# A change to a kernel

A Trainium2 kernel in raw Bass. Each change is traced through the code before it is run; then its result is given, and at the end why.

## The inputs

From the reference program:

~~~python
D_MODEL = 2048
BATCH = 1
SEQ = 256
DEPTH = 2
CHUNK = 64
QBLOCK = 128
N_MEM = 256
EPS = 1e-6
NEG = -1e30
FOX_HEADS = 8
FOX_HEAD_DIM = 128
FOX_WIDTH = FOX_HEADS * FOX_HEAD_DIM
MLA_HEADS = 8
MLA_NOPE = 128
MLA_ROPE = 64
MLA_V = 128
MLA_Q_RANK = 512
MLA_KV_RANK = 256
MLA_WIDTH = MLA_HEADS * MLA_V
ROPE_THETA = 10000.0
GLA_HEADS = 4
GLA_KEY_WIDTH = D_MODEL // 2
GLA_VAL_WIDTH = D_MODEL
GLA_DV = GLA_VAL_WIDTH // GLA_HEADS
GLA_GATE_RANK = 16
GLA_TAU = 16.0
MEM_HEADS = 4
MEM_HEAD_DIM = 128
MEM_WIDTH = MEM_HEADS * MEM_HEAD_DIM
EVEN_SIZES = (FOX_WIDTH, FOX_WIDTH, FOX_WIDTH, FOX_HEADS, FOX_WIDTH,
              MLA_Q_RANK, MLA_KV_RANK, MLA_ROPE, MLA_WIDTH,
              MEM_WIDTH, MEM_WIDTH)
ODD_SIZES = (GLA_KEY_WIDTH, GLA_KEY_WIDTH, GLA_VAL_WIDTH, GLA_GATE_RANK, GLA_VAL_WIDTH,
             MEM_WIDTH, MEM_WIDTH)
EVEN_IN = sum(EVEN_SIZES)
ODD_IN = sum(ODD_SIZES)
EVEN_MIX = FOX_WIDTH + MLA_WIDTH + MEM_WIDTH
N_EVEN = (DEPTH + 1) // 2
~~~

The reference program's inputs, by name, type and shape:

~~~text
x: float32 [1, 256, 2048]
mem: float32 [1, 256, 2048]
positions: int32 [1, 256]
e_norm_w: float32 [1, 2048]
e_w_in: float32 [1, 2048, 6984]
e_fox_b_f: float32 [1, 8]
e_mla_q_norm_w: float32 [1, 512]
e_mla_w_uq: float32 [1, 512, 1536]
e_mla_kv_norm_w: float32 [1, 256]
e_mla_w_ukv: float32 [1, 256, 2048]
e_mem_norm_w: float32 [1, 2048]
e_w_mem_kv: float32 [1, 2048, 1024]
e_w_out: float32 [1, 2560, 2048]
o_norm_w: float32 [1, 2048]
o_w_in: float32 [1, 2048, 7184]
o_gla_w_a2: float32 [1, 16, 1024]
o_gla_b_a: float32 [1, 1024]
o_gla_norm_w: float32 [1, 512]
o_mem_norm_w: float32 [1, 2048]
o_w_mem_kv: float32 [1, 2048, 1024]
o_w_out: float32 [1, 2560, 2048]
final_norm_w: float32 [2048]
~~~

## The kernel

This version passes the check below. Parts that the changes do not touch are left out, as marked.

~~~python
from contextlib import ExitStack
import numpy as np
import concourse.bass as bass
from concourse import mybir
F32 = mybir.dt.float32
F32R = mybir.dt.float32r
BF16 = mybir.dt.bfloat16
I32 = mybir.dt.int32
ALU = mybir.AluOpType
ACT = mybir.ActivationFunctionType
AX = mybir.AxisListType
P = 128
D = 2048
SEQ = 256
TT = SEQ // P
EPS = 1e-6
NEG = -1e30
FOX_H, MLA_H, MEM_H, GLA_H = 8, 8, 4, 4
HD = 128
ROPE = 64
QRANK, KVRANK = 512, 256
MLA_Q, MLA_KV = HD + ROPE, 2 * HD
GLA_DK, GLA_DV = 256, 512
GRANK = 16
TAU = 16.0
CHUNK = 64
MEMW = MEM_H * HD
# ... lines 28 to 33 stand in the diff
E_FF = 3 * FOXW
E_FG = E_FF + FOX_H
E_CQ = E_FG + FOXW
E_CKV = E_CQ + QRANK
# ... lines 38 to 40 left out
O_GA = 2 * GLA_H * GLA_DK + GLA_H * GLA_DV
O_GG = O_GA + GRANK
O_MQ = O_GG + GLA_H * GLA_DV
# ... lines 44 to 54 stand in the diff
def plan_streams():
    full = [2 * c for c in range(8)]
# ... lines 57 to 74 stand in the diff
        Stream("uq", "e_mla_w_uq", [0, 2], [16, 18], pan(0, 3), 0, tr("cq", [0, 2])),
# ... lines 76 to 88 stand in the diff
        x.chunk0, x.panel0 = chunk, panel
        chunk += x.kc * x.n
        panel += x.n
    return s
STREAMS = plan_streams()
AT = {s.name: s for s in STREAMS}
CHUNKS = STREAMS[-1].chunk0 + STREAMS[-1].kc * STREAMS[-1].n
GATES = ("fg", "memg_e", "mg", "gg", "memg_o")
HEADS = ([("fox", h, 0) for h in range(FOX_H)] + [("mem", h, 0) for h in range(MEM_H)]
         + [("mla", h, 0) for h in range(MLA_H)] + [("mem", h, 1) for h in range(MEM_H)])
V_MEM0, V_MLA, V_MEM1 = FOX_H, FOX_H + MEM_H, FOX_H + MEM_H + MLA_H
NH = len(HEADS)
NORMS = ["mem", "x_e", "cq", "ckv", "x_o"] + [f"gla{i}" for i in range(GLA_H * TT)] + ["final"]
def plan_schedule():
    at = []
    def put(n, step, *arg):
        at.append((n, len(at), step, arg))
    def transposes(stage, js, first, per=2):
        for i, j in enumerate(js):
            put(first + i // per, "T", stage, j)
    def head(v, n, b=1, d=3, e=4):
        put(n, "A", v)
        put(n + b, "B", v)
# ... lines 112 to 118 stand in the diff
    put(c, "sq", "x_e")
    for j in range(16):
        put(c + j // 2, "S", "x_e", j)
# ... lines 122 to 136 stand in the diff
    transposes("mix_e", range(16, 20), c + 5)
    put(c + 3, "kr")
# ... lines 139 to 144 left out
    for i in range(4):
        last = c + 4 * i + 3
        put(last + (i < 3), "sq", "x_o", i)
        if i < 3:
# ... lines 149 to 171 stand in the diff
def plan_banks():
    tp, sc = {}, {}
    def tp_use(*key):
        tp[key] = len(tp)
# ... lines 176 to 183 stand in the diff
                tp_use("Ar", *arg)
        elif step == "B":
# ... lines 186 to 188 left out
        elif step in ("G0", "G1"):
# ... lines 190 to 194 left out
TP, SC = plan_banks()
# ... lines 196 to 200 left out
PANEL_OF = {s.chunk0 + s.kc * (i + 1) - 1: (s, i) for s in STREAMS for i in range(s.n)}
def lin(a, coef, q):
# ... lines 203 to 213 stand in the diff
        top = (nc.sbuf_base + 63) // 64 * 64
        def region(nbytes):
            nonlocal top
            at = top
            top += (nbytes + 63) // 64 * 64
            return at
        def place(name, shape, dt=F32, at=None):
            if at is None:
                at = region(int(np.prod(shape[1:])) * (2 if dt == BF16 else 4))
            return nc.alloc_sbuf_tensor_at(name, shape, dt, offset=at)
        xres = place("xres", [P, TT, D])
# ... lines 225 to 250 left out
        proj_at = region(32 * KB)
        proj = place("proj", [P, TT, 4096], F32, proj_at)
        mem_t = place("mem_t", [P, D // P, SEQ], F32, proj_at)
        mem_rows = place("mem_rows", [P, TT, D], F32, proj_at + 16 * KB)
        x_t = place("x_t", [P, D // P, SEQ], F32, proj_at + 16 * KB)
        mk = [place(f"mk{i}", [P, TT, MEMW], F32, region_1 + (16 + 20 * i) * KB) for i in range(2)]
        gain_row = place("gain_row", [P, D], F32, proj_at)
# ... lines 258 to 260 left out
        mv = [place(f"mv{i}", [P, TT, MEMW], F32, mv_at[i]) for i in range(2)]
# ... lines 262 to 268 stand in the diff
        c_pos = place("c_pos", [P, SEQ], F32R, c_at)
        c_neg = place("c_neg", [P, SEQ], F32R, c_at + KB)
        q_rot_t = [place(f"q_rot_t{i}", [P, SEQ], F32, c_at + KB * i) for i in range(2)]
        qk1 = [place(f"qk1_{i}", [P, SEQ], F32, c_at + KB * i) for i in range(2)]
        junk = place("junk", [P, PW], BF16)
        ident = place("ident", [P, P])
        ident_b = place("ident_b", [P, P], BF16)
        fox_mask = place("fox_mask", [P, P], BF16)
        mla_mask = place("mla_mask", [P, P], BF16)
        gla_mask = place("gla_mask", [P, CHUNK])
        gains = place("gains", [P, G_COLS])
        half_gla = place("half_gla", [P, GLA_DV // P])
        sel_f = place("sel_f", [P, FOX_H])
        sel = place("sel", [P, FOX_H], F32R)
        fbias = place("fbias", [FOX_H, 1])
        cos = place("cos", [P, TT, ROPE // 2])
        sin = place("sin", [P, TT, ROPE // 2])
        freq = place("freq", [P, ROPE // 2])
        pos_i = place("pos_i", [P, TT], I32)
        pos_f = place("pos_f", [P, TT])
        ssq = place("ssq", [P, len(NORMS), TT, 4])
        rms = place("rms", [P, len(NORMS), TT])
        rms_half = place("rms_half", [P, len(NORMS), TT])
        ntmp = place("ntmp", [P, TT, 4])
# ... lines 293 to 300 stand in the diff
        fz, fa, fs, fp = (place(f"fox_{n}", [FOX_H, SEQ], F32, s0 + 12 * KB + KB * i) for i, n in enumerate("zasp"))
        t_ang, t_n = (place(f"trig_{n}", [P, TT, ROPE // 2], F32, s0 + 18 * KB + KB * i)
# ... lines 303 to 309 stand in the diff
        reset = place("reset", [P, 2 * SEQ], BF16, s1 + 19 * KB)
        assert top <= nc.sbuf_usable_end, (top, nc.sbuf_usable_end)
        bank = [ctx.enter_context(nc.psum_tensor(f"bank{i}", [P, PW], F32)) for i in range(8)]
        acc = [bank[0:2], bank[2:4]]
# ... lines 314 to 317 left out
        def sem(name):
# ... lines 319 to 325 stand in the diff
        hi_ready, lo_ready = sem("hi_ready"), sem("lo_ready")
        chunk_used = sem("chunk_used")
        acc_free = [sem(f"acc_free{i}") for i in range(2)]
        tanh_ready = sem("tanh_ready")
        tp_ready = sem("tp_ready")
        tp_free = [sem(f"tp_free{i}") for i in range(2)]
        t_hi_ready = sem("t_hi_ready")
# ... lines 333 to 335 left out
        consts_ready, masks_ready, sel_ready = sem("consts_ready"), sem("masks_ready"), sem("sel_ready")
        sq_ready, rms_ready = sem("sq_ready"), sem("rms_ready")
        angle_ready, trig_ready = sem("angle_ready"), sem("trig_ready")
        rope_k_ready, rope_q_ready = sem("rope_k_ready"), sem("rope_q_ready")
        fox_abs_ready, fox_exp_ready, c_ready = sem("fox_abs_ready"), sem("fox_exp_ready"), sem("c_ready")
        gla_log_ready, gla_cum_ready, gla_exp_ready = (
            sem("gla_log_ready"), sem("gla_cum_ready"), sem("gla_exp_ready"))
        gla_end_ready, gla_decay_ready = sem("gla_end_ready"), sem("gla_decay_ready")
# ... lines 344 to 350 stand in the diff
            def link(ins):
                count[0] += 1
                ins.then_inc(s, 1)
                eng.wait_ge(s, count[0])
# ... lines 355 to 357 left out
        def wait_evac(eng, name, i=None):
            s = AT[name]
            m = s.panel0 + (s.n - 1 if i is None else i)
            eng.wait_ge(acc_free[m % 2], 2 * (m // 2) + 2)
# ... lines 362 to 396 left out
        def values(v, k):
            kind, h, layer = HEADS[v]
# ... lines 399 to 406 left out
            return {"fox": MIX_FOX, "mla": MIX_MLA, "mem": MIX_MEM}[kind] + h * HD
# ... lines 408 to 419 stand in the diff
            if s.name in ("mem_e", "mem_o"):
                layer = int(s.name == "mem_o")
                if i == 1:
# ... lines 423 to 433 stand in the diff
        def run_streams(eng, chunk, side_work, lag):
            def side(s, i, c, q):
                back = c - lag
                if q is None:
                    side_work(s.chunk0 + i * s.kc + back, None)
# ... lines 439 to 445 stand in the diff
                            side(s, i, c, q)
                        chunk(s, i, c, q)
                        if not lag:
# ... lines 449 to 458 stand in the diff
                        i += 1
            for n in range(CHUNKS - lag, CHUNKS + 1):
                side_work(n, None)
        def chunk_no(s, i, c, q):
# ... lines 463 to 490 stand in the diff
                        sp.dma_start(mem_rows[:, t, :],
                                     t_in["mem"][0, t * P:(t + 1) * P, :]).then_inc(mem_rows_in, 16)
                if n == 13:
                    sp.wait_ge(sq_ready, 1)
                    sp.dma_start(x_t[:, :, :], t_in["x_t"].rearrange("(k p) m -> p k m", p=P)).then_inc(x_t_in, 16)
# ... lines 496 to 502 stand in the diff
                    sp.wait_ge(gla_out_ready, GLA_H * TT)
# ... lines 504 to 513 stand in the diff
            g = nc.gpsimd
# ... lines 515 to 557 left out
            norm(3, 1, KVRANK)
# ... lines 559 to 565 stand in the diff
                                  proj[:, t, kc:kc + H2], proj[:, t, kc + H2:kc + ROPE],
# ... lines 567 to 586 left out
            for i in range(GLA_H * TT):
# ... lines 588 to 590 left out
                g.tensor_tensor(rms[:, k + i, 0:1], ntmp[:, 0, 2:3], rms[:, 4, i % TT:i % TT + 1],
                                ALU.mult).then_inc(rms_ready, 1)
            norm(len(NORMS) - 1, 4, D)
        @block.scalar
# ... lines 595 to 609 stand in the diff
                if n >= RING:
                    act.wait_ge(chunk_used, chunk_no(s, i, c, q) - RING + 1)
                a.activation(slot(hi, s, i, c), slot(raw, s, i, c), ACT.Copy).then_inc(hi_ready, 1)
# ... lines 613 to 661 left out
            def step_t(stage, j):
                u = TP["T", stage, j]
                act.wait_ge(tp_ready, u + 1)
                if stage == "mix_o" and j == 0:
                    act.wait_ge(sel_ready, 1)
                a.activation(act_hi[region_of(stage)][:, slot_of(stage, j), :], tp("T", stage, j)[:, 0:SEQ],
# ... lines 668 to 681 stand in the diff
                kind, h, _ = HEADS[v]
                scale = float((HD + ROPE) ** -0.5 if kind == "mla" else HD ** -0.5)
                if v >= 2:
                    act.wait_ge(score_ready, v - 1)
                act.wait_ge(tp_ready, TP["A", v] + 1)
# ... lines 687 to 693 left out
                if ("Ar", v) in TP:
# ... lines 695 to 697 left out
                    a.activation(q_rot_t[h // 2 % 2][:, :], tp("Ar", v)[:, 0:SEQ], ACT.Copy,
                                 scale=scale).then_inc(tp_free[TP["Ar", v] % 2], 1)
            def step_b(v):
# ... lines 701 to 704 left out
                elif v >= d:
                    act.wait_ge(tp_ready, TP["D", v - d] + 1)
                for t, c, n in spans(v):
# ... lines 708 to 716 stand in the diff
                if h:
# ... lines 718 to 732 left out
            def step_ge(h):
                u = TP["Ge", h]
                act.wait_ge(tp_ready, u + 1)
                a.activation(g_ke[:, :], tp("Ge", h)[:, 0:GLA_DK], ACT.Copy).then_inc(tp_free[u % 2], 1)
            def step_go(h, t):
                i = TT * h + t
                act.wait_ge(gla_out_ready, i + 1)
# ... lines 740 to 746 stand in the diff
                    move_out(*PANEL_OF[n], q)
# ... lines 748 to 751 left out
            for step, arg in BEFORE:
# ... lines 753 to 784 stand in the diff
                if n >= RING:
                    dve.wait_ge(chunk_used, chunk_no(s, i, c, q) - RING + 1)
                d.tensor_tensor(slot(lo, s, i, c), slot(raw, s, i, c), slot(hi, s, i, c).bitcast(F32),
                                ALU.subtract).then_inc(lo_ready, 1)
# ... lines 789 to 807 left out
                d.scalar_tensor_tensor(act_lo[r][:, at, :], tp("T", stage, j)[:, 0:SEQ], gain_of(stage, j),
                                       act_hi[r][:, at, :].bitcast(F32), ALU.mult,
                                       ALU.subtract).then_inc(tp_free[TP["T", stage, j] % 2], 1)
# ... lines 811 to 816 left out
            def step_mk(layer, i):
                u = TP["mk", layer, i]
                dve.wait_ge(tp_ready, u + 1)
                d.tensor_copy(mkt[layer][:, 2 * i:2 * i + 2, :].rearrange("p h m -> p (h m)"),
                              tp("mk", layer, i)[:, :]).then_inc(tp_free[u % 2], 1)
            def step_kr():
                u = TP["kr",]
# ... lines 824 to 830 stand in the diff
                                ALU.add).then_inc(tp_free[u % 2], 1)
# ... lines 832 to 837 stand in the diff
                link(d.tensor_tensor(fs[:, :], fs[:, :], fa[:, :], ALU.mult))
                link(d.tensor_tensor(fa[:, :], fs[:, :], fs[:, :], ALU.mult))
                link(d.tensor_scalar(fp[:, :], fa[:, :], 1.0 / 17, None, ALU.mult))
# ... lines 841 to 846 stand in the diff
                link(d.tensor_tensor_scan(fp[:, :], fa[:, :], fz[:, :], 0.0, ALU.mult, ALU.add))
                dve.wait_ge(masks_ready, 1)
                link(d.tensor_copy(c_pos[:, :], c_zero[:, :]))
                link(d.tensor_copy(c_pos[0:FOX_H, :], fp[:, :]))
                link(d.tensor_tensor(c_pos[32:32 + FOX_H, :], fp[:, :], c_pos[0:FOX_H, :].bitcast(F32),
                                     ALU.subtract))
                link(d.tensor_scalar(c_neg[:, :], c_pos[:, :].bitcast(F32), -1.0, None, ALU.mult))
                d.tensor_copy(ident_b[:, :], ident[:, :])
                d.tensor_copy(sel[:, :], sel_f[:, :]).then_inc(c_ready, 1)
            def step_b(v):
                dve.wait_ge(score_ready, v + 1)
                for t, c, n in spans(v):
                    last = d.tensor_reduce(neg_max[:, v, t:t + 1], sc("B", v)[:, c:c + n], AX.X, ALU.max,
                                           negate=True)
# ... lines 861 to 866 left out
                d.tensor_copy(pt_of(v)[:, 0:n], tp("D", v)[:, 0:n]).then_inc(tp_free[u % 2], 1)
# ... lines 868 to 878 left out
                    last = d.scalar_tensor_tensor(g, sc("B", v)[:, t * P:(t + 1) * P], rinv[:, v, t:t + 1], g,
                                                  ALU.mult, ALU.mult)
# ... lines 881 to 884 left out
                d.tensor_copy(ga_t[:, :], tp("gaT")[0:GRANK, 0:SEQ]).then_inc(tp_free[u % 2], 1)
# ... lines 886 to 905 left out
                d.scalar_tensor_tensor(g_qd[:, :], tp("Gq", h)[:, :], float(GLA_DK ** -0.5), g_ep[:, :],
                                       ALU.mult, ALU.mult).then_inc(tp_free[u % 2], 1)
# ... lines 908 to 918 left out
                link(d.tensor_tensor(g_a[:, :], tp("Gk", h)[:, :], g_a[:, :], ALU.mult))
# ... lines 920 to 925 left out
                d.tensor_tensor(g_en[:, :], tp("Gk", h)[:, :], g_en[:, :], ALU.mult).then_inc(tp_free[u % 2], 1)
# ... lines 927 to 933 left out
                d.tensor_copy(g_att[0:CHUNK, :, CHUNK:P], b[0:CHUNK, :, CHUNK:P]).then_inc(sc_free[SC["Ga", h] % 2], 1)
# ... lines 935 to 939 left out
            def step_go(h, t):
                i = TT * h + t
                k = NORMS.index("gla0") + i
                dve.wait_ge(rms_ready, k + 1)
                g = gate[1][:, t, h * GLA_DV:(h + 1) * GLA_DV]
                d.scalar_tensor_tensor(g, sc("Go", h, t)[:, :], rms[:, k, 0:1], g, ALU.mult,
                                       ALU.mult).then_inc(sc_free[SC["Go", h, t] % 2], 1)
# ... lines 947 to 954 stand in the diff
                    move_out(*PANEL_OF[n], q)
# ... lines 956 to 959 left out
            for step, arg in BEFORE:
                if step in steps:
                    steps[step](*arg)
# ... lines 963 to 972 stand in the diff
            pe.wait_ge(consts_ready, 1)
            def tr(dst, src):
                return nc.tensor.transpose(dst, src, ident[:, :])
# ... lines 976 to 985 left out
            def project(s, i, c, q):
                w = s.cols[i][1]
                m = s.panel0 + i
                if c == 0 and m >= 2:
                    pe.wait_ge(acc_free[m % 2], lin(2 * (m // 2), 2, q))
                if i == 0 and s.ready and q is None:
                    for key in s.ready(c):
                        if key in S_INDEX:
                            pe.wait_ge(staged_lo, S_INDEX[key] + 1)
# ... lines 995 to 1003 stand in the diff
                        xl = act_lo[s.act][:, k, t * P:(t + 1) * P]
# ... lines 1005 to 1009 left out
            def step_t(stage, j):
# ... lines 1011 to 1030 left out
            def step_mk(layer, i):
                b = take_tp("mk", layer, i)
                wait_evac(pe, "mem_o" if layer else "mem_e", 0)
                for h in range(2):
                    for t in range(TT):
# ... lines 1036 to 1046 stand in the diff
                pe.wait_ge(rope_k_ready, 1)
                for z in range(2):
# ... lines 1049 to 1052 left out
            def step_a(v):
                kind, h, layer = HEADS[v]
# ... lines 1055 to 1109 left out
            def step_e(v):
                wait_tp_free(pe, "D", v)
# ... lines 1112 to 1114 left out
                              start=(k == 0), stop=(i + 1 == len(bl) or bl[i + 1][0] != t))
# ... lines 1116 to 1124 stand in the diff
                wait_tp_free(pe, "gaT")
                pe.wait_ge(wa2_in, 16)
                for kk in range(2):
                    c = h * GLA_DK + kk * P
                    last = mm(b[:, kk * SEQ:(kk + 1) * SEQ], wa2[:, c:c + P], ga_t[:, :], start=True, stop=True)
# ... lines 1130 to 1137 stand in the diff
                        last = tr(b[:, kk * SEQ + t * P:kk * SEQ + (t + 1) * P], proj[:, t, c:c + P])
# ... lines 1139 to 1145 left out
            def step_ga(h):
# ... lines 1147 to 1156 left out
                last.then_inc(gla_att_ready, 1)
# ... lines 1158 to 1163 stand in the diff
                wait_tp_free(pe, "Ge", h)
# ... lines 1165 to 1168 left out
            def step_g1(h):
# ... lines 1170 to 1173 left out
                for kk in range(2):
                    wait_tp_free(pe, "Gs", h, kk)
# ... lines 1176 to 1182 stand in the diff
                     "G0": step_g0, "G1": step_g1}
# ... lines 1184 to 1192 left out
WEIGHTS = ["x", "mem", "e_w_in", "e_fox_b_f", "e_mla_w_uq", "e_mla_w_ukv", "e_w_mem_kv", "e_w_out",
           "o_w_in", "o_gla_w_a2", "o_w_mem_kv", "o_w_out", "final_norm_w"]
def kernel(**inputs):
    import concourse.bacc as bacc
    from concourse.bass_utils import run_bass_kernel_spmd
    arrays = {name: np.ascontiguousarray(inputs[name]) for name in WEIGHTS}
    def columns(name):
        return np.asarray(inputs[name])[0].reshape(-1, P).T
    arrays["gains"] = np.ascontiguousarray(np.concatenate([columns(n) for n in (
        "e_norm_w", "o_norm_w", "e_mem_norm_w", "o_mem_norm_w", "e_mla_q_norm_w", "e_mla_kv_norm_w",
        "o_gla_norm_w", "o_gla_b_a")], axis=1))
# ... lines 1204 to 1213 stand in the diff
    t_in = {name: nc.dram_tensor(f"in_{name}", a.shape, mybir.dt.from_np(a.dtype), kind="ExternalInput").ap()
# ... lines 1215 to 1219 left out
~~~

## The check

Each version is built for the chip and then run in the instruction-level simulator with its race detector on. The run must end, and the outputs must be finite and agree with the reference within bounds. A version can fail by a data race, a semaphore race, a deadlock, NaN or inf, wrong values, a read of memory that it has not written, or a refusal by the build. The simulator fills memory that was never written with NaN and refuses most reads of bytes that still belong to an earlier tile.

## Change 1, to the kernel above

~~~diff
--- before.py
+++ after.py
@@ -28,6 +28,9 @@
 FOXW = FOX_H * HD
 MIX = 2560
 MIX_KT = MIX // P
+CKVW = KVRANK + ROPE + FOX_H
+MQGA = MEMW + GRANK
+MEM_T_CUT = (0, 2, 4, 8, 12, 16)
 RING = 4
 LAG = 4
 PW = 512
@@ -44,11 +47,13 @@
 O_MEMG = O_MQ + MEMW
 G_E, G_O, G_EM, G_OM, G_CQ, G_CKV, G_GLA, G_BA = 0, 16, 32, 48, 64, 68, 70, 74
 G_COLS = 82
+KR_AT = 3 * FOXW + QRANK + KVRANK
+FF_AT = KR_AT + ROPE
+KR_SCRATCH = FF_AT + FOX_H
 MIX_FOX, MIX_MLA, MIX_MEM = 0, FOXW, 2 * FOXW
 class Stream:
-    def __init__(self, name, w, ktiles, slots, cols, act, ready=None, per=2):
+    def __init__(self, name, w, ktiles, slots, cols, act, ready=None):
         self.name, self.w, self.ktiles, self.slots, self.cols = name, w, ktiles, slots, cols
-        self.per = per
         self.act, self.ready = act, ready
         self.kc = len(ktiles)
         self.n = len(cols)
@@ -57,18 +62,16 @@
     pan = lambda c0, n: [(c0 + PW * i, PW) for i in range(n)]
     def tr(stage, js):
         return lambda c: [(stage, js[c]), (stage, js[c] + 1)]
-    def all_of(stage):
-        return lambda c: [(stage, j) for j in range(16)]
     out1 = [0, 2, 4, 6, 16, 18]
     out2 = [8, 10, 12, 14]
+    first_o = [16, 18, 0, 2, 4, 6, 8, 10]
     s = [
         Stream("mem_e", "e_w_mem_kv", full, full, pan(0, 2), 0, tr("mem_e", full)),
         Stream("mem_o", "o_w_mem_kv", full, full, pan(0, 2), 1, tr("mem_o", full)),
         Stream("fox", "e_w_in", full, full, pan(0, 6), 0, tr("x_e", full)),
-        Stream("ff", "e_ff_w", [0], [0], [(0, FOX_H)], 0, per=16),
         Stream("fg", "e_w_in", full, full, pan(E_FG, 2), 0),
         Stream("cq", "e_w_in", full, full, pan(E_CQ, 1), 0),
-        Stream("ckv", "e_w_in", full, full, [(E_CKV, KVRANK + ROPE)], 0),
+        Stream("ckv", "e_ckv_ff", full, full, [(0, CKVW)], 0),
         Stream("mq_e", "e_w_in", full, full, pan(E_MQ, 1), 0),
         Stream("memg_e", "e_w_in", full, full, pan(E_MEMG, 1), 0),
         Stream("mg", "e_w_in", full, full, pan(E_MG, 2), 0),
@@ -76,13 +79,12 @@
         Stream("ukv", "e_mla_w_ukv", [0], [12], pan(0, 4), 0, tr("ckv", [0])),
         Stream("out1_e", "e_w_out", out1, out1, pan(0, 4), 0, tr("mix_e", out1)),
         Stream("out2_e", "e_w_out", out2, out2, pan(0, 4), 0, tr("mix_e", out2)),
-        Stream("ga", "o_ga_w", [0], [0], [(0, GRANK)], 1, all_of("x_o"), per=16),
+        Stream("mq_o", "o_mq_ga", full, full, [(0, MQGA // 2), (MQGA // 2, MQGA // 2)], 1, tr("x_o", full)),
+        Stream("memg_o", "o_w_in", full, full, pan(O_MEMG, 1), 1),
         Stream("gqkv", "o_w_in", full, full, pan(0, 8), 1),
         Stream("gg", "o_w_in", full, full, pan(O_GG, 4), 1),
-        Stream("mq_o", "o_w_in", full, full, pan(O_MQ, 1), 1),
-        Stream("memg_o", "o_w_in", full, full, pan(O_MEMG, 1), 1),
-        Stream("out1_o", "o_w_out", full, full, pan(0, 4), 1, tr("mix_o", full)),
-        Stream("out2_o", "o_w_out", [16, 18], [16, 18], pan(0, 4), 1, tr("mix_o", [16, 18])),
+        Stream("out1_o", "o_w_out", first_o, first_o, pan(0, 4), 1, tr("mix_o", first_o)),
+        Stream("out2_o", "o_w_out", [12, 14], [12, 14], pan(0, 4), 1, tr("mix_o", [12, 14])),
     ]
     chunk = panel = 0
     for x in s:
@@ -112,7 +114,7 @@
         put(n + d, "D", v)
         put(n + e, "E", v)
     for j in range(16):
-        put(j // 2 - LAG - 1, "S", "mem_e", j)
+        put(j // 2 - LAG - (j < 2), "S", "mem_e", j)
         put(4 + j // 2, "S", "mem_o", j)
     put(3, "sq", "mem")
     c = AT["mem_o"].chunk0
@@ -122,15 +124,17 @@
     for i in range(2):
         put(c + 3 + i, "mk", 0, i)
         put(c + 12 + i, "mk", 1, i)
-    c = AT["fg"].chunk0
-    put(c + 5, "ffT")
+    put(AT["fg"].chunk0 + 2, "trig")
     c = AT["ckv"].chunk0
     put(c + 1, "sq", "cq")
     transposes("cq", range(4), c + 2)
     c = AT["mq_e"].chunk0
     put(c + 1, "sq", "ckv")
-    for v in range(FOX_H + MEM_H):
-        head(v, c - 1 + (5 * v + 1) // 2)
+    for i in range(3):
+        put(c + (0, 1, 2)[i], "ff", i)
+    head(0, c + 1, b=2)
+    for v in range(1, FOX_H + MEM_H):
+        head(v, c + 1 + (5 * v + 1) // 2)
     c = AT["uq"].chunk0
     transposes("ckv", range(2), c, 1)
     transposes("mix_e", range(8), c + 1)
@@ -149,23 +153,22 @@
             transposes("x_o", range(4 * i, 4 * i + 4), last + 1)
     for j in range(12, 16):
         put(last, "T", "x_o", j)
+    c = AT["memg_o"].chunk0
+    put(c + 1, "gaT")
+    for i in range(MEM_H):
+        head(V_MEM1 + i, c + 5 + 3 * i)
     c = AT["gqkv"].chunk0
-    put(c + 1, "gaT")
-    c = AT["gg"].chunk0
     for h in range(GLA_H):
-        n = c + 11 * h
+        n = c + 52 + 11 * h
         put(n, "Gz", h)
         for i, step in enumerate(("Gq", "Gk", "Ge", "Ga", "G0", "G1")):
             put(n + 4 + i, step, h)
+    transposes("mix_o", range(16, 20), AT["gg"].chunk0 + 8)
     c = AT["out1_o"].chunk0
-    for j in range(4):
-        put(c - 1, "T", "mix_o", j)
-    transposes("mix_o", range(4, 16), c)
-    for i in range(MEM_H):
-        head(V_MEM1 + i, c + 1 + 4 * i)
-    transposes("mix_o", range(16, 20), AT["out2_o"].chunk0 - 4)
+    transposes("mix_o", range(16), c - 1)
     for i in range(4):
-        put(AT["out2_o"].chunk0 + 2 * i + 2, "sq", "final", i)
+        put(AT["out2_o"].chunk0 + 2 * i + 1, "y", i)
+        put(AT["out2_o"].chunk0 + 2 * i + 1, "sq", "final", i)
     at.sort()
     return [(n, step, arg) for n, _, step, arg in at]
 SCHEDULE = plan_schedule()
@@ -176,8 +179,10 @@
     def sc_use(*key):
         sc[key] = len(sc)
     for _, step, arg in SCHEDULE:
-        if step in ("T", "mk", "ffT", "kr", "gaT", "Gz", "Gq", "Gk", "Ge", "D"):
+        if step in ("T", "mk", "kr", "gaT", "Gz", "Gq", "Gk", "Ge", "D"):
             tp_use(step, *arg)
+        elif step == "ff" and arg[0] == 0:
+            tp_use("ffT")
         elif step == "A":
             tp_use(step, *arg)
             if HEADS[arg[0]][0] == "mla" and HEADS[arg[0]][1] % 2 == 0:
@@ -203,11 +208,14 @@
     return a if q is None else q * coef + a
 def looped(s):
     if s.n < 6 or s.kc % 2:
-        return 0
-    pairs = (s.n - 1) // 2
-    first = s.chunk0 + s.kc
+        return 0, 0
+    begin = 1 if s.n == 6 else 2
+    pairs = (s.n - 2) // 2
+    if begin == 2:
+        pairs -= 1
+    first = s.chunk0 + begin * s.kc
     assert not [n for n in AFTER if first - LAG <= n < first + pairs * 2 * s.kc], s.name
-    return pairs
+    return begin, pairs
 def build(nc, t_in, out):
     with ExitStack() as ctx:
         KB = 1024
@@ -262,7 +270,7 @@
         wa2 = place("wa2", [GRANK, GLA_H * GLA_DK], F32, mk_at[0])
         p1 = place("p1", [P, 2 * SEQ], F32, mv_at[0])
         pt1 = place("pt1", [P, 2 * SEQ], F32, mv_at[0] + 2 * KB)
-        mq = place("mq", [P, TT, MEMW])
+        mq = place("mq", [P, TT, MQGA])
         th_at = region(4 * KB)
         th = [place(f"tanh{i}", [P, PW], F32, th_at + 2 * KB * i) for i in range(TT)]
         c_at = region(2 * KB)
@@ -293,8 +301,6 @@
         mhalf = place("mhalf", [P, TT])
         half_pi = place("half_pi", [P, 1])
         ones = place("ones", [P, 1])
-        ff = place("ff", [P, TT, FOX_H])
-        ga = place("ga", [P, TT, GRANK])
         neg_max = place("neg_max", [P, NH, TT])
         rsum = place("rsum", [P, NH, TT])
         rinv = place("rinv", [P, NH, TT])
@@ -303,7 +309,7 @@
                       for i, n in enumerate("an"))
         rope_a, rope_b = (place(f"rope_{n}", [P, MLA_H, ROPE // 2], F32, proj_at + 14 * KB + KB * i)
                           for i, n in enumerate("ab"))
-        kr_a, kr_b = (place(f"kr_{n}", [P, ROPE // 2], F32, proj_at + (4096 + 3904 + 64 * i) * 4)
+        kr_a, kr_b = (place(f"kr_{n}", [P, ROPE // 2], F32, proj_at + (4096 + KR_SCRATCH + 64 * i) * 4)
                       for i, n in enumerate("ab"))
         c_zero = place("c_zero", [P, SEQ], BF16, c_at + KB)
         ga_t = place("ga_t", [GRANK, SEQ], F32, c_at)
@@ -319,7 +325,7 @@
             return ctx.enter_context(nc.semaphore(name))
         mem_rows_in, x_in, small_in, wa2_in, row_in, out_done = map(
             sem, ("mem_rows_in", "x_in", "small_in", "wa2_in", "row_in", "out_done"))
-        mem_t_in = [sem(f"mem_t_in{i}") for i in range(4)]
+        mem_t_in = [sem(f"mem_t_in{i}") for i in range(len(MEM_T_CUT) - 1)]
         x_t_in = sem("x_t_in")
         staged_hi, staged_lo = sem("staged_hi"), sem("staged_lo")
         raw_in = [sem(f"raw_in{i}") for i in range(RING)]
@@ -344,7 +350,8 @@
         gla_q_ready, gla_ops_ready, gla_att_ready = (
             sem("gla_q_ready"), sem("gla_ops_ready"), sem("gla_att_ready"))
         gla_out_ready = sem("gla_out_ready")
-        final_ready = sem("final_ready")
+        y_ready, left_ready, right_ready = sem("y_ready"), sem("left_ready"), sem("right_ready")
+        gains_in = sem("gains_in")
         act_step, dve_step, pool_step = sem("act_step"), sem("dve_step"), sem("pool_step")
         def linker(eng, s):
             count = [0]
@@ -408,12 +415,12 @@
         gate_panels = [(s, i) for s in STREAMS if s.name in GATES for i in range(s.n)]
         gate_index = {(s.name, i): k for k, (s, i) in enumerate(gate_panels)}
         def gate_dst(s, i):
-            layer = 0 if s.chunk0 < AT["ga"].chunk0 else 1
+            layer = 0 if s.chunk0 < AT["mq_o"].chunk0 else 1
             c = {"fg": MIX_FOX, "mg": MIX_MLA, "memg_e": MIX_MEM, "gg": 0, "memg_o": MIX_MEM}[s.name] + i * PW
             return gate[layer][:, :, c:c + PW]
         def norm_of(s):
             return NORMS.index({"e_w_mem_kv": "mem", "o_w_mem_kv": "mem", "e_w_in": "x_e", "o_w_in": "x_o",
-                                "e_ff_w": "x_e", "o_ga_w": "x_o",
+                                "e_ckv_ff": "x_e", "o_mq_ga": "x_o",
                                 "e_mla_w_uq": "cq", "e_mla_w_ukv": "ckv"}[s.w])
         def copy_dst(s, i, t, q):
             w = s.cols[0][1]
@@ -423,11 +430,7 @@
                     return mv[layer][:, t, :]
                 return mk[layer][:, t, :]
             if s.name in ("mq_e", "mq_o"):
-                return mq[:, t, :]
-            if s.name == "ff":
-                return ff[:, t, :]
-            if s.name == "ga":
-                return ga[:, t, :]
+                return mq[:, t, i * w:(i + 1) * w]
             base = {"fox": 0, "gqkv": 0, "uq": 0, "ukv": MLA_H * MLA_Q, "cq": 3 * FOXW,
                     "ckv": 3 * FOXW + QRANK}[s.name]
             return proj[:, t, bass.ds(lin(base + i * PW, 2 * PW, q), w)]
@@ -439,7 +442,7 @@
                 elif back in (-1, s.kc - 1):
                     side_work(s.chunk0 + i * s.kc + back, q)
             for s in STREAMS:
-                pairs = looped(s)
+                begin, pairs = looped(s)
                 def panel(i, q):
                     for c in range(s.kc):
                         if lag:
@@ -449,10 +452,10 @@
                             side(s, i, c, q)
                 i = 0
                 while i < s.n:
-                    if i == 1 and pairs:
+                    if i == begin and pairs:
                         with eng.Fori(0, pairs) as q:
-                            panel(1, q)
-                            panel(2, q)
+                            panel(begin, q)
+                            panel(begin + 1, q)
                         i += 2 * pairs
                     else:
                         panel(i, None)
@@ -463,28 +466,26 @@
             return lin(s.chunk0 + i * s.kc + c, 2 * s.kc, q)
         def slot(ring, s, i, c):
             n, w = s.chunk0 + i * s.kc + c, s.cols[i][1]
-            return ring[:, n % RING, 0:s.per * w].rearrange("p (k n) -> p k n", k=s.per)
+            return ring[:, n % RING, 0:2 * w].rearrange("p (k n) -> p k n", k=2)
         block = ctx.enter_context(nc.Block())
         @block.sync
         def _(sp):
             def load_mem_t(i):
-                sp.dma_start(mem_t[:, 4 * i:4 * i + 4, :],
-                             t_in["mem_t"][4 * P * i:4 * P * (i + 1), :].rearrange("(k p) m -> p k m", p=P)
+                k0, k1 = MEM_T_CUT[i], MEM_T_CUT[i + 1]
+                sp.dma_start(mem_t[:, k0:k1, :],
+                             t_in["mem_t"][P * k0:P * k1, :].rearrange("(k p) m -> p k m", p=P)
                              ).then_inc(mem_t_in[i], 16)
             def load(s, i, c, q):
                 n = s.chunk0 + i * s.kc + c
                 if n >= RING:
                     sp.wait_ge(lo_ready, chunk_no(s, i, c, q) - RING + 1)
                 c0, w = s.cols[i]
-                if s.per == 2:
-                    kt = s.ktiles[c]
-                    src = t_in[s.w][0, kt * P:(kt + 2) * P, bass.ds(lin(c0, 2 * PW, q), w)]
-                    src = src.rearrange("(k p) n -> p k n", p=P)
-                else:
-                    src = t_in[s.w]
+                kt = s.ktiles[c]
+                src = t_in[s.w][0, kt * P:(kt + 2) * P, bass.ds(lin(c0, 2 * PW, q), w)]
+                src = src.rearrange("(k p) n -> p k n", p=P)
                 sp.dma_start(slot(raw, s, i, c), src).then_inc(raw_in[n % RING], 16)
             def side_work(n, q):
-                if 0 <= n < 3:
+                if 0 <= n < len(MEM_T_CUT) - 2:
                     load_mem_t(n + 1)
                 if n == 4:
                     for t in range(TT):
@@ -496,7 +497,7 @@
                 if n == 17:
                     for t in range(TT):
                         sp.dma_start(xres[:, t, :], t_in["x"][0, t * P:(t + 1) * P, :]).then_inc(x_in, 16)
-                if n == AT["ga"].chunk0 - 4:
+                if n == AT["mq_o"].chunk0:
                     sp.wait_ge(score_ready, V_MLA)
                     sp.dma_start(wa2[:, :], t_in["o_gla_w_a2"][0]).then_inc(wa2_in, 16)
                 if n == AT["out2_o"].chunk0 - 8:
@@ -504,10 +505,13 @@
                     sp.dma_start(gain_row[:, :], t_in["final_norm_w"].partition_broadcast(P)).then_inc(row_in, 16)
             load_mem_t(0)
             run_streams(sp, load, side_work, 0)
+            half = D // 2
             for t in range(TT):
-                sp.wait_ge(final_ready, t + 1)
-                sp.dma_start(out[0, t * P:(t + 1) * P, :], y[:, t, :]).then_inc(out_done, 16)
-            sp.wait_ge(out_done, 16 * TT)
+                for i, ready in enumerate((left_ready, right_ready)):
+                    sp.wait_ge(ready, t + 1)
+                    sp.dma_start(out[0, t * P:(t + 1) * P, i * half:(i + 1) * half],
+                                 y[:, t, i * half:(i + 1) * half]).then_inc(out_done, 16)
+            sp.wait_ge(out_done, 16 * 2 * TT)
         @block.gpsimd
         def _(pool):
             link = linker(pool, pool_step)
@@ -559,7 +563,7 @@
             pool.wait_ge(trig_ready, 1)
             link(g.memset(k_rot[:, :, :, :, :], 0.0))
             wait_evac(pool, "ckv")
-            kc = 3 * FOXW + QRANK + KVRANK
+            kc = KR_AT
             for t in range(TT):
                 for z in range(2):
                     last = rotate(k_rot[:, t, z, z, 0:H2], k_rot[:, t, z, z, H2:ROPE],
@@ -595,15 +599,16 @@
         def _(act):
             link = linker(act, act_step)
             a = nc.scalar
-            a.dma_start(gains[:, :], t_in["gains"]).then_inc(small_in, 16)
+            a.dma_start(gains[:, :], t_in["gains"]).then_inc(gains_in, 16)
             a.dma_start(pos_i[:, :], t_in["pos"]).then_inc(small_in, 16)
             a.dma_start(freq[:, :], t_in["freq"]).then_inc(small_in, 16)
             a.dma_start(fbias[:, :], t_in["e_fox_b_f"].rearrange("a h -> h a")).then_inc(small_in, 16)
-            act.wait_ge(angle_ready, 1)
-            act.wait_ge(consts_ready, 1)
-            a.activation(sin[:, :, :], t_ang[:, :, :], ACT.Sin)
-            a.activation(cos[:, :, :], t_n[:, :, :], ACT.Sin, bias=half_pi[:, 0:1],
-                         scale=-1.0).then_inc(trig_ready, 1)
+            def step_trig():
+                act.wait_ge(angle_ready, 1)
+                act.wait_ge(consts_ready, 1)
+                a.activation(sin[:, :, :], t_ang[:, :, :], ACT.Sin)
+                a.activation(cos[:, :, :], t_n[:, :, :], ACT.Sin, bias=half_pi[:, 0:1],
+                             scale=-1.0).then_inc(trig_ready, 1)
             def split_hi(s, i, c, q):
                 n = s.chunk0 + i * s.kc + c
                 act.wait_ge(raw_in[n % RING], lin(16 * (n // RING + 1), 16 * 2 * s.kc // RING, q))
@@ -668,14 +673,15 @@
                              ACT.Copy, scale=gain_of(stage, j)).then_inc(t_hi_ready, 1)
             def step_s(stage, j):
                 if S_INDEX[stage, j] == 0:
-                    act.wait_ge(small_in, 16 * 4)
+                    act.wait_ge(gains_in, 16)
                 src = mem_t
                 if stage == "x_e":
                     act.wait_ge(chunk_used, AT["mem_o"].chunk0)
                     act.wait_ge(x_t_in, 16)
                     src = x_t
                 else:
-                    act.wait_ge(mem_t_in[j // 4], 16)
+                    piece = max(i for i, k in enumerate(MEM_T_CUT) if k <= j)
+                    act.wait_ge(mem_t_in[piece], 16)
                 a.activation(act_hi[int(stage == "mem_o")][:, j, :], src[:, j, :], ACT.Copy,
                              scale=gain_of(stage, j)).then_inc(staged_hi, 1)
             def step_a(v):
@@ -708,9 +714,10 @@
                     last = a.activation(p_of(v)[:, c:c + n], sc("B", v)[:, c:c + n], ACT.Exp,
                                         bias=neg_max[:, v, t:t + 1], accum_out=rsum[:, v, t:t + 1])
                 last.then_inc(exp_ready, 1)
-            def step_ff():
-                act.wait_ge(fox_abs_ready, 1)
-                a.activation(fs[:, :], fa[:, :], ACT.Exp, scale=-1.0).then_inc(fox_exp_ready, 1)
+            def step_ff(part):
+                if part == 0:
+                    act.wait_ge(fox_abs_ready, 1)
+                    a.activation(fs[:, :], fa[:, :], ACT.Exp, scale=-1.0).then_inc(fox_exp_ready, 1)
             def step_gz(h):
                 u = TP["Gz", h]
                 act.wait_ge(tp_ready, u + 1)
@@ -740,7 +747,7 @@
                 act.wait_ge(sq_ready, NORMS.index("gla0") + i)
                 a.activation(junk[:, :], sc("Go", h, t)[:, :], ACT.Square,
                              accum_out=ssq[:, NORMS.index("gla0") + i, 0, 0:1]).then_inc(sq_ready, 1)
-            steps = {"T": step_t, "S": step_s, "A": step_a, "B": step_b, "ffT": step_ff, "Gz": step_gz,
+            steps = {"T": step_t, "S": step_s, "A": step_a, "B": step_b, "ff": step_ff, "trig": step_trig, "Gz": step_gz,
                      "Ge": step_ge, "sq": squares, "G0": lambda h: step_go(h, 0), "G1": lambda h: step_go(h, 1)}
             def side_work(n, q):
                 if n in PANEL_OF:
@@ -753,32 +760,40 @@
                 if step in steps:
                     steps[step](*arg)
             run_streams(act, split_hi, side_work, LAG)
+            k = len(NORMS) - 1
+            act.wait_ge(rms_ready, k + 1)
+            act.wait_ge(y_ready, D // PW)
+            for t in range(TT):
+                a.activation(y[:, t, D // 2:D], y[:, t, D // 2:D], ACT.Copy,
+                             scale=rms[:, k, t:t + 1]).then_inc(right_ready, 1)
         @block.vector
         def _(dve):
             link = linker(dve, dve_step)
             d = nc.vector
-            dve.wait_ge(small_in, 16 * 4)
-            link(d.tensor_copy(pos_f[:, :], pos_i[:, :]))
-            for t in range(TT):
-                last = d.tensor_scalar(t_ang[:, t, :], freq[:, :], pos_f[:, t:t + 1], None, ALU.mult)
-            link(last)
-            link(d.tensor_scalar(t_n[:, :, :], t_ang[:, :, :], float(1 / (2 * np.pi)), None, ALU.mult))
-            magic = float(1.5 * 2 ** 23)
-            link(d.tensor_scalar(t_n[:, :, :], t_n[:, :, :], magic, magic, ALU.add, ALU.subtract))
-            rest, parts = 2 * np.pi, []
-            for i in range(5):
-                grid = 2.0 ** (-3 - 6 * i)
-                part = np.floor(rest / grid) * grid if i < 4 else rest
-                parts.append(float(part))
-                rest -= part
-            for part in parts:
-                link(d.scalar_tensor_tensor(t_ang[:, :, :], t_n[:, :, :], -part, t_ang[:, :, :],
-                                            ALU.mult, ALU.add))
-            top_angle = 3.1415925
-            link(d.tensor_scalar(t_ang[:, :, :], t_ang[:, :, :], top_angle, -top_angle, ALU.min, ALU.max))
-            d.scalar_tensor_tensor(t_n[:, :, :], t_ang[:, :, :], -1.0, t_ang[:, :, :], ALU.mult,
-                                   ALU.max).then_inc(angle_ready, 1)
-            d.tensor_scalar(half_gla[:, :], gains[:, G_GLA:G_GLA + 4], 0.5, None, ALU.mult).then_inc(sel_ready, 1)
+            def step_trig():
+                dve.wait_ge(small_in, 16 * 3)
+                dve.wait_ge(gains_in, 16)
+                link(d.tensor_copy(pos_f[:, :], pos_i[:, :]))
+                for t in range(TT):
+                    last = d.tensor_scalar(t_ang[:, t, :], freq[:, :], pos_f[:, t:t + 1], None, ALU.mult)
+                link(last)
+                link(d.tensor_scalar(t_n[:, :, :], t_ang[:, :, :], float(1 / (2 * np.pi)), None, ALU.mult))
+                magic = float(1.5 * 2 ** 23)
+                link(d.tensor_scalar(t_n[:, :, :], t_n[:, :, :], magic, magic, ALU.add, ALU.subtract))
+                rest, parts = 2 * np.pi, []
+                for i in range(5):
+                    grid = 2.0 ** (-3 - 6 * i)
+                    part = np.floor(rest / grid) * grid if i < 4 else rest
+                    parts.append(float(part))
+                    rest -= part
+                for part in parts:
+                    link(d.scalar_tensor_tensor(t_ang[:, :, :], t_n[:, :, :], -part, t_ang[:, :, :],
+                                                ALU.mult, ALU.add))
+                top_angle = 3.1415925
+                link(d.tensor_scalar(t_ang[:, :, :], t_ang[:, :, :], top_angle, -top_angle, ALU.min, ALU.max))
+                d.scalar_tensor_tensor(t_n[:, :, :], t_ang[:, :, :], -1.0, t_ang[:, :, :], ALU.mult,
+                                       ALU.max).then_inc(angle_ready, 1)
+                d.tensor_scalar(half_gla[:, :], gains[:, G_GLA:G_GLA + 4], 0.5, None, ALU.mult).then_inc(sel_ready, 1)
             def split_lo(s, i, c, q):
                 n = s.chunk0 + i * s.kc + c
                 dve.wait_ge(hi_ready, chunk_no(s, i, c, q) + 1)
@@ -824,7 +839,7 @@
                 dve.wait_ge(tp_ready, u + 1)
                 d.tensor_copy(k_rot_t[:, :, :].rearrange("p z m -> p (z m)"),
                               tp("kr")[:, :]).then_inc(tp_free[u % 2], 1)
-            def step_ff():
+            def ff_abs():
                 u = TP["ffT",]
                 dve.wait_ge(tp_ready, u + 1)
                 d.tensor_scalar(fz[:, :], tp("ffT")[0:FOX_H, 0:SEQ], fbias[:, 0:1], None,
@@ -832,6 +847,7 @@
                 dve.wait_ge(tp_free[u % 2], u // 2 + 1)
                 d.scalar_tensor_tensor(fa[:, :], fz[:, :], -1.0, fz[:, :], ALU.mult,
                                        ALU.max).then_inc(fox_abs_ready, 1)
+            def ff_series():
                 dve.wait_ge(fox_exp_ready, 1)
                 link(d.tensor_scalar(fa[:, :], fs[:, :], 2.0, None, ALU.add))
                 link(d.reciprocal(fa[:, :], fa[:, :]))
@@ -841,6 +857,7 @@
                 for odd in range(15, 1, -2):
                     link(d.scalar_tensor_tensor(fp[:, :], fp[:, :], 1.0 / odd, fa[:, :], ALU.add, ALU.mult))
                 link(d.scalar_tensor_tensor(fp[:, :], fp[:, :], 1.0, fs[:, :], ALU.add, ALU.mult))
+            def ff_sum():
                 link(d.tensor_scalar(fz[:, :], fz[:, :], 0.0, None, ALU.min))
                 link(d.scalar_tensor_tensor(fz[:, :], fp[:, :], -2.0, fz[:, :], ALU.mult, ALU.add))
                 link(d.memset(fa[:, :], 1.0))
@@ -947,8 +964,15 @@
             def step_g0(h):
                 step_state(h)
                 step_go(h, 0)
-            steps = {"T": step_t, "S": step_s, "mk": step_mk, "kr": step_kr, "ffT": step_ff, "B": step_b, "D": step_d,
-                     "E": step_e, "gaT": step_ga_t, "Gz": step_gz, "Gq": step_gq, "Gk": step_gk, "Ga": step_ga,
+            def step_y(i):
+                cols = slice(i * PW, (i + 1) * PW)
+                wait_evac(dve, "out2_o", i)
+                dve.wait_ge(row_in, 16)
+                for t in range(TT):
+                    last = d.tensor_tensor(y[:, t, cols], xres[:, t, cols], gain_row[:, cols], ALU.mult)
+                last.then_inc(y_ready, 1)
+            steps = {"T": step_t, "S": step_s, "mk": step_mk, "kr": step_kr, "B": step_b, "D": step_d,
+                     "ff": lambda i: (ff_abs, ff_series, ff_sum)[i](), "trig": step_trig, "y": step_y, "E": step_e, "gaT": step_ga_t, "Gz": step_gz, "Gq": step_gq, "Gk": step_gk, "Ga": step_ga,
                      "G0": step_g0, "G1": lambda h: step_go(h, 1)}
             def side_work(n, q):
                 if n in PANEL_OF:
@@ -963,10 +987,10 @@
             run_streams(dve, split_lo, side_work, LAG)
             k = len(NORMS) - 1
             dve.wait_ge(rms_ready, k + 1)
-            dve.wait_ge(row_in, 16)
+            dve.wait_ge(y_ready, D // PW)
             for t in range(TT):
-                d.scalar_tensor_tensor(y[:, t, :], xres[:, t, :], rms[:, k, t:t + 1], gain_row[:, :], ALU.mult,
-                                       ALU.mult).then_inc(final_ready, 1)
+                d.tensor_scalar(y[:, t, 0:D // 2], y[:, t, 0:D // 2], rms[:, k, t:t + 1], None,
+                                ALU.mult).then_inc(left_ready, 1)
         @block.tensor
         def _(pe):
             mm = nc.tensor.matmul
@@ -995,9 +1019,9 @@
                         else:
                             wait_tp_free(pe, "T", *key)
                 pe.wait_ge(lo_ready, chunk_no(s, i, c, q) + 1)
-                for j in range(s.per):
+                for j in range(2):
                     k = s.slots[c] + j
-                    first, end = (c == 0 and j == 0), (c == s.kc - 1 and j == s.per - 1)
+                    first, end = (c == 0 and j == 0), (c == s.kc - 1 and j == 2 - 1)
                     wh, wl = slot(hi, s, i, c)[:, j, :], slot(lo, s, i, c)[:, j, :]
                     for t in range(TT):
                         xh = act_hi[s.act][:, k, t * P:(t + 1) * P]
@@ -1036,11 +1060,13 @@
                         c = (2 * i + h) * HD
                         last = tr(b[:, h * SEQ + t * P:h * SEQ + (t + 1) * P], mk[layer][:, t, c:c + HD])
                 last.then_inc(tp_ready, 1)
-            def step_ff():
+            def step_ff(part):
+                if part:
+                    return
                 b = take_tp("ffT")
-                wait_evac(pe, "ff")
+                wait_evac(pe, "ckv")
                 for t in range(TT):
-                    last = tr(b[0:FOX_H, t * P:(t + 1) * P], ff[:, t, :])
+                    last = tr(b[0:FOX_H, t * P:(t + 1) * P], proj[:, t, FF_AT:FF_AT + FOX_H])
                 last.then_inc(tp_ready, 1)
             def step_kr():
                 b = take_tp("kr")
@@ -1116,9 +1142,9 @@
                 last.then_inc(out_ready, 1)
             def step_ga_t():
                 b = take_tp("gaT")
-                wait_evac(pe, "ga")
+                wait_evac(pe, "mq_o")
                 for t in range(TT):
-                    last = tr(b[0:GRANK, t * P:(t + 1) * P], ga[:, t, :])
+                    last = tr(b[0:GRANK, t * P:(t + 1) * P], mq[:, t, MEMW:MQGA])
                 last.then_inc(tp_ready, 1)
             def step_gz(h):
                 b = take_tp("Gz", h)
@@ -1130,8 +1156,8 @@
                 last.then_inc(tp_ready, 1)
             def step_gqk(step, h, base):
                 b = take_tp(step, h)
-                wait_evac(pe, "gqkv")
-                wait_evac(pe, "gqkv", 6)
+                wait_evac(pe, "gqkv", 2)
+                wait_evac(pe, "gqkv", 3)
                 for kk in range(2):
                     for t in range(TT):
                         c = base + h * GLA_DK + kk * P
@@ -1158,6 +1184,8 @@
             def step_g0(h):
                 at = 2 * GLA_H * GLA_DK + h * GLA_DV
                 b = take_sc("Go", h, 0)
+                wait_evac(pe, "gqkv", 6)
+                wait_evac(pe, "gqkv", 7)
                 pe.wait_ge(sc_free[SC["Ga", h] % 2], SC["Ga", h] // 2 + 1)
                 mm(b[:, :], g_att[:, 0, :], proj[:, 0, at:at + GLA_DV], start=True,
                    stop=True).then_inc(gla_out_ready, 1)
@@ -1176,7 +1204,7 @@
                     last = mm(b[:, :], g_qs[:, kk * P:(kk + 1) * P], g_st[:, kk, :], start=False,
                               stop=(kk == 1))
                 last.then_inc(gla_out_ready, 1)
-            steps = {"T": step_t, "mk": step_mk, "ffT": step_ff, "kr": step_kr, "A": step_a, "B": step_b,
+            steps = {"T": step_t, "mk": step_mk, "ff": step_ff, "kr": step_kr, "A": step_a, "B": step_b,
                      "D": step_d, "E": step_e, "gaT": step_ga_t, "Gz": step_gz,
                      "Gq": lambda h: step_gqk("Gq", h, 0),
                      "Gk": lambda h: step_gqk("Gk", h, GLA_H * GLA_DK), "Ge": step_ge, "Ga": step_ga,
@@ -1204,10 +1232,10 @@
     arrays["pos"] = np.ascontiguousarray(np.asarray(inputs["positions"]).reshape(TT, P).T)
     arrays["x_t"] = np.ascontiguousarray(arrays["x"][0].T)
     arrays["mem_t"] = np.ascontiguousarray(arrays["mem"][0].T)
-    def narrow(w, c, n):
-        return np.ascontiguousarray(w[0][:, c:c + n].reshape(D // P, P, n).transpose(1, 0, 2))
-    arrays["e_ff_w"] = narrow(arrays["e_w_in"], E_FF, FOX_H)
-    arrays["o_ga_w"] = narrow(arrays["o_w_in"], O_GA, GRANK)
+    def packed(name, *cols):
+        return np.ascontiguousarray(np.concatenate([arrays[name][:, :, c:c + n] for c, n in cols], axis=2))
+    arrays["e_ckv_ff"] = packed("e_w_in", (E_CKV, KVRANK + ROPE), (E_FF, FOX_H))
+    arrays["o_mq_ga"] = packed("o_w_in", (O_MQ, MEMW), (O_GA, GRANK))
     f = np.float32(1.0) / (np.float32(10000.0) ** (np.arange(0, ROPE, 2, dtype=np.float32) / np.float32(ROPE)))
     arrays["freq"] = np.ascontiguousarray(np.broadcast_to(f.astype(np.float32), (P, ROPE // 2)))
     nc = bacc.Bacc("TRN2", target_bir_lowering=False, num_devices=1)
~~~

### Trace

1. Hunks in order.
- Constants: `CKVW` = 256+64+8 = 328, `MQGA` = 528, `MEM_T_CUT`, `KR_AT` = 3840, `FF_AT` = 3904, `KR_SCRATCH` = 3912.
- `Stream` loses `per`. Streams `ff` and `ga` merge into `ckv` (328 columns) and `mq_o` (two panels of 264). `mq_o` and `memg_o` move before `gqkv`; out1_o and out2_o get new k tiles.
- Schedule: S earlier, `trig` at fg+2, ff in three parts, mem heads of layer 1 at memg_o+5, Gz at gqkv+52, gaT at memg_o+1, mix_o transposes, `y`.
- Bank plan: `ffT` is keyed on ff part 0. `looped` returns begin and pairs.
- Buffers: mq widened, `ff` and `ga` removed, kr scratch shifted.
- Semaphores: five mem_t_in, y_ready, left_ready, right_ready, gains_in.
- Copy destinations, SP loads and the output in four DMAs.
- Act and DVE: trig becomes a step, ff is split, the last scaling is halved between them.
- PE: ff and ga transposes read proj and mq; gqkv waits are split into (2,3) and (6,7). Host packs two weights.

2. Gains. One DMA increments `gains_in`, three increment `small_in`; Act waits 16 on the first, DVE 48 on the second plus 16 on gains. Each wait is for the full total. fbias is read in `ff_abs`, after DVE's step_trig at fg+2, so its load is covered. A wait on small_in in left-out Pool code cannot be seen.

3. mem_t pieces. Cuts 0,2,4,8,12,16 give pieces 0..4; piece 0 is loaded first, then n = 0..3 load 1..4 (`0 <= n < 4`). Act's j=2 picks piece 1, j=15 piece 4. Chunk 4 waits lo_ready >= 1, which needs only pieces issued earlier. S for j=2,3 sits at n=-3, run at c=1 before that chunk. No stall.

4. Loop of gqkv. n=8: begin = 2, pairs = 3-1 = 2, so panels 2..5 loop, and 6 and 7 unroll. In the loop, at c=3, back = -1: panel 2 of trip 0 evacuates panel 1 with q=0, trip 1 evacuates panel 1+2 = 3. After the loop, panel 6 at c=3 takes n = chunk0+47, panel 5. The barred range is gqkv+12 to gqkv+47. Last head: A at memg_o+14, E at memg_o+18 = gqkv+10. First Gz at gqkv+52. The assertion holds. fox keeps begin 1, pairs 2.

5. Does PE read mq before both panels are evacuated? Head 2 reads columns 256..383, across the 264 boundary. `wait_evac(pe, "mq_o")` names panel 1 only, whose parity differs from panel 0, but Act evacuates both panels in order, so the wait covers panel 0 too. Besides, memg_o is panel m+2, and its chunk 0 waits `acc_free[m % 2]` for panel m on PE before any head at memg_o+5. Panel 0 is therefore covered by project's own wait. gaT reads columns 512:528, all in panel 1 (264..527), and waits for it.

6. ckv and ff. The slot needs 2*328 = 656 of 1024 elements, the bank 328 of 512. Evacuation writes proj columns 3584..3911, so FF_AT 3904:3912 is written before step_ff's `wait_evac(pe, "ckv")`. kr_a starts at column 3912 of t=1, kr_b at 3976, ending 4008 < 4096. rope_b covers columns 3840..4095 of t=0 and thus the ff columns, but only for the uq rotation, after ff has been transposed at mq_e. No clash.

7. ff order. Act's exp waits fox_abs_ready, set in part 0 on DVE; series at c+1 waits fox_exp_ready; sum at c+2. Head 0 has A at c+1 and B at c+3, so c_ready is scheduled before B. No cycle appears.

8. gaT and its buffer. `ga_t = place("ga_t", [GRANK, SEQ], F32, c_at)` occupies bytes c_at..c_at+1023 on partitions 0..15. Two other tensors lie there: `c_pos` and `q_rot_t[0]`, both finished by layer 1, and `qk1 = [place(f"qk1_{i}", [P, SEQ], F32, c_at + KB * i) ...]`. So the lifetime of ga_t must not cross use of qk1_0. Who uses qk1? Its selector is left out (lines 362 to 396). fox needs c_pos and c_neg at exactly these bytes and MLA needs q_rot_t there, so neither can be its user. p1 and pt1 beside it lie on mv[0], which is free only after layer 0's mem heads, so the suffix 1 means the layer. That leaves the four mem heads of layer 1, v = 20..23, two buffers.

9. The lifetimes before the change: gaT at gqkv+1, all four Gz inside gg (last at gg+33 of a 48-chunk stretch), heads at out1_o+1 and later. ga_t was dead before qk1 was born.
After the change: gaT at memg_o+1; A of heads 20..23 at memg_o+5, +8, +11, +14; Gz at gqkv+52, +63, +74, +85 (gqkv = memg_o+8). ga_t is written first, then step_a of Act copies queries to qk1, then `mm(b[...], wa2[:, c:c + P], ga_t[:, :], ...)` reads the same bytes.

10. Is it a race or wrong data? DVE's ga_t copy runs at lag 4, before its split of chunk memg_o+5. PE waits `lo_ready` for that chunk before A of head 20 (also memg_o+5), and Act waits tp_ready of that A. The Trainium skill states that VectorE and ScalarE queues are strict FIFO, so the chain from ga_t's write to Act's write looks ordered. Gz on PE comes long after it has consumed Act's queries. Both accesses are ordered, only in the wrong lifetime. The bytes are written and finite: partitions 0..15 of qk1_0, holding queries scaled by 128**-0.5, in place of the 16 gate ranks. wa2 then yields wrong gate logits for all four GLA heads, and decays and outputs change. Log-sigmoid over 16 keeps them finite.

11. Remaining places. wa2 is loaded at mq_o.chunk0 after score_ready 12, early enough for Gz. mix_o transposes 16..19 at gg+8 follow E at gqkv+10; slots 16..19 do not touch x_o's 0..15. first_o needs j = 16..19 before out1_o and j = 0,1 at out1_o-1; met. Final: y panels are written after wait_evac and row_in; Act and DVE scale disjoint halves after y_ready 4; SP waits each half. Whether y, whose placement is left out, overlaps what out2_o still reads cannot be seen.

12. Weighing. The pointed fault is ga_t held across the heads that use qk1 at c_at, resting on the inferred selector. It would strike on every schedule, with ordered accesses and finite contents, so the comparison should reject it. A race report on those bytes is the second possibility. Other places closed on printed lines. Forecast: the run should end, with wrong GLA outputs.

Verdict before the run: it gives wrong values (chance of passing: 14 in 100).

### Result

The version read memory that it had not written, or went out of bounds.

~~~text
RuntimeError: Attempt to read data for sbuf tensor ga_t_140 (id: 97) accessed memory that's potentially conflicting with
  - qk1_0_101 (line 231, 
~~~

## Trying a fix

Step 9 already names the fault: a read of `ga_t_140` meets `qk1_0_101`, its neighbour at `c_at`; the message is cut after "line 231,". This repair puts the `ga_t` write after head 22's scores and before the first `Gz`. Moving `gaT` needs no extra SBUF.

~~~diff
--- before.py
+++ after.py
@@ -155,8 +155,8 @@
         put(last, "T", "x_o", j)
     c = AT["memg_o"].chunk0
-    put(c + 1, "gaT")
     for i in range(MEM_H):
         head(V_MEM1 + i, c + 5 + 3 * i)
     c = AT["gqkv"].chunk0
+    put(c + 11, "gaT")
     for h in range(GLA_H):
         n = c + 52 + 11 * h
~~~

The last head ends at gqkv+10, so `gaT` at gqkv+11 follows every use of `qk1_0`, and `tp_ready` orders the copy behind them; `Gz` starts at gqkv+52. The looped range starts at gqkv+12, so the assertion holds. Columns 512:528 of `mq` stay untouched meanwhile. Bank numbers follow the schedule. The main risk is a second fault behind this one, such as the left-out placement of `y` or waits of the moved heads. Chance of passing: 77 in 100.

The patched version deadlocked.

~~~text
DeadlockException: Deadlock detected!
simulate(): machine quiescent with 20 timeline(s) still parked — deadlock:
  core 0 I-1180: parked on SemWait { wait: SyncWait { sync_type: semaphore, id: 137, ant_name: Some("sq_ready"), wait_mode: sem_ge_imm, wait_value: Some(6), wait_reg: None }, receive_overhead_ns: 35 }
  core 0 I-1182: parked on DeviceAcquire { device: Engine { engine: Pool, component: WAIT_STAGE }, role: OTHER, parts: DeviceParts { mask: 65535, mode: 0 } }
  core 0 I-1184: parked on DeviceAcquire { device: Engine { engine: Pool, component: WAIT_STAGE }, role: OTHER, parts: DeviceParts { mask: 65535, mode: 0 } }
  core 0 I-1186: parked on DeviceAcquire { device: Engine { engine: Pool, component: WAIT_STAGE }, role: OTHER, parts: DeviceParts { mask: 65535, mode: 0 } }
[cut]
~~~

### A second try, on top of the first

The read of `ga_t` no longer fails; a deadlock behind it shows. Pool waits for `sq_ready` 6, likely the squares of `gla0`; the message is cut. With `c + 52`, `G0` of head 0 stands at gqkv+60, where PE waits for panel 7, whose chunks 56..63 PE itself has yet to run. The same line has a second slip: DVE's `step_go` multiplies gate columns of gg panel h, which ends at gqkv+71+8h, while `G0` stands at gqkv+60+11h, earlier for all heads. A weaker wait would leave that, so the schedule must move: `c + 64 + 9 * h` puts `G0` at 72, 81, 90, 99. The last `G1`, at 100, precedes transposes 12 and 13 at out1_o+5 = 101.

~~~diff
--- before.py
+++ after.py
@@ -160,5 +160,5 @@
     put(c + 11, "gaT")
     for h in range(GLA_H):
-        n = c + 52 + 11 * h
+        n = c + 64 + 9 * h
         put(n, "Gz", h)
         for i, step in enumerate(("Gq", "Gk", "Ge", "Ga", "G0", "G1")):
~~~

Panel 7 ends at 63 and each gg panel ends before its head's `G0`, so both slips close. `Gz` of the next head shares a chunk with `G1` of the last one and sorts after it. Head h feeds `mix_o` tiles 4h..4h+3, transposed later than its `G1`. Head 3 now overlaps out1_o and the transposes of tiles 0..11, so waits and buffers in left-out lines carry the risk, as does a third fault. Chance of passing: 70 in 100.

The patched version passed the check.

The run confirms both schedule lines together; it was not on a chip, and no run tests the gate slip alone. The patch cures the crossed lifetime and the deadlock, giving up an early `gaT` and twelve chunks of head 0's lead, so its `Gz` is back at chunk 0 of `gg`, where it stood before the change, and head 3 now overlaps `out1_o`. "whose chunks 56..63 PE itself has yet to run" is false: by gqkv+60 chunks 56..60 have run. The first try's "its neighbour at `c_at`" is also wrong: `qk1_0` and `ga_t` start at the same offset. That `sq_ready` 6 belongs to `gla0` agrees with `act.wait_ge(sq_ready, NORMS.index("gla0") + i)`, where the index is 5. The cut message does not show PE's wait, and the line that sets PE's lag is left out, so PE's part in the deadlock is read from `step_g0` and the schedule.

## Why change 1 failed

The rule of the first fault is in the check section: the simulator refuses most reads of bytes that still belong to an earlier tile. Before the change `qk1` was first written at `out1_o`+1 and later, after the last `Gz` at old `gg`+33, and that order protected the shared bytes. By the code's order a chip would be harmed: the gate matmul would take what the heads left there, by the printed `scale` in `step_a` probably scaled queries, as gate ranks, giving wrong values (not run).

The second fault was in the change from the start, behind the first. An engine runs its queue in order, so a wait on PE must not need chunks that PE issues later. Before the change `G0` of head 0 stood at `gg`+8, after all of `gqkv` and one chunk after `gg` panel 0 ended, which kept both the value columns and the gate ready.

The trace in hindsight. Steps 8 and 9 reached the real pair and the order of events. The first slip is the classification. Step 10 says "The bytes are written and finite" and concludes that wrong gate logits follow; step 12 then forecasts a rejection by comparison. The check section says that most such reads are refused, and this one was, so the first `Gz` fails before any output exists to compare. Wrong values describe what the first fault alone would do on a chip. Step 12's second possibility, a race report, did not appear either; step 10's ordering had already argued against it.

The second slip is larger. Step 1 lists the new waits on panels 6 and 7, but no step sets them against `G0` at `gqkv`+60. So "Other places closed on printed lines" and "the run should end" in step 12 are false: with the first fault gone the run deadlocked. Step 9 gave the new `Gz` places without comparing them with the `gg` panels that `step_go` multiplies; the patched version puts every `G0` after its panel.

Three side remarks are false without touching the verdict. Step 8 says "Two other tensors lie there" and then lists three: `c_pos`, `q_rot_t[0]` and `qk1_0`. Step 1's "S earlier" is wrong for `mem_e`: j < 2 keep their place and j of 2 or more move one chunk later. Step 9's "all four Gz inside gg" is wrong for the kernel before the change: `gg` has 32 chunks, so the last `Gz` at `gg`+33 lay in `mq_o`, still before the heads. The counts in steps 3, 4 and 6 and the after-change counts in step 9 hold on recount.

To carry over. When a schedule change moves steps past each other, list the tensors placed at one offset and check that each one's last read still precedes the next one's first write. Under this checker a crossed lifetime is mostly met as a refused read, even when the accesses are ordered and the bytes finite. Then set each moved step's chunk against the last chunk of every panel that it waits for or reads.
